# A change to a kernel

A Trainium2 kernel in Tile. Each change is traced through the code before it is run; then its result is given, and at the end why.

## The inputs

From the reference program:

~~~python
D_MODEL = 1024
BATCH = 1
SEQ = 256
DEPTH = 1
ATTN_HEADS = 6
ATTN_HEAD_DIM = 64
ATTN_WIDTH = ATTN_HEADS * ATTN_HEAD_DIM
MOBA_BLOCK = 256
MOBA_TOPK = 3
MOBA_QUERY_CHUNK = 64
SSD_HEADS = 6
SSD_HEAD_DIM = 64
SSD_WIDTH = SSD_HEADS * SSD_HEAD_DIM
SSD_GROUPS = 2
SSD_STATE = 128
SSD_CONV = 4
SSD_CHUNK = 128
XBC_WIDTH = SSD_WIDTH + 2 * SSD_GROUPS * SSD_STATE
POOL_WINDOWS = (2, 4, 8, 16)
POOL_GROUPS = len(POOL_WINDOWS)
POOL_GROUP_DIM = 64
POOL_WIDTH = POOL_GROUPS * POOL_GROUP_DIM
MIX_WIDTH = ATTN_WIDTH + SSD_WIDTH + POOL_WIDTH
IN_PROJ_WIDTH = 3 * ATTN_WIDTH + SSD_WIDTH + XBC_WIDTH + SSD_HEADS + POOL_WIDTH
FFN_HIDDEN = ((8 * D_MODEL // 3 + 255) // 256) * 256
NORM_EPS = 1e-6
NEG_INF = -1e30
CTX_LEN = 256
GRID_W = 64
N_HEADS = 8
HEAD_DIM = 64
D_ATTN = N_HEADS * 2 * HEAD_DIM
D_HYENA = D_MODEL
SHORT_CONV = 3
FILTER_EMB = 33
FILTER_ORDER = 64
DECAY_TARGET = 1e-2
FAST_DECAY_PCT = 0.3
SLOW_DECAY_PCT = 1.5
D_FF = 2816
ROPE_THETA = 10000.0
def setup_inputs(seed=0):
    out = dict(first_inputs(seed))
    for name, value in second_inputs(seed + 1).items():
        if name != "x":
            out[name + "_2"] = value
    return out
def setup_inputs(seed=0):
    import zlib
    import numpy as np
    out = dict(_drawn_inputs(seed))
    spreads = {}
    factors = {'conv_b': 3.688,
     'b_ada_2': 3.528,
     'norm_g_2': 4.758,
     'hy_conv_b_2': 8.0,
     'filt_b1_2': 6.502,
     'filt_b2_2': 5.885,
     'filt_b3_2': 4.794,
     'filt_freq_2': 8.0,
     'lambda_k1_2': 8.0,
     'subln_g_2': 8.0}
    for name, (base, spread) in spreads.items():
        noise = np.random.default_rng([zlib.crc32(name.encode()), seed]).standard_normal(out[name].shape)
        drawn = base * np.exp(spread * noise) if base else spread * noise
        out[name] = jnp.asarray(drawn.astype(out[name].dtype))
    for name, factor in factors.items():
        out[name] = (out[name] * factor).astype(out[name].dtype)
    return out
~~~

## The kernel

This version passes the check below. Parts that the changes do not touch are left out, as marked.

~~~python
import math
from contextlib import ExitStack
import numpy as np
import concourse.bass as bass
import concourse.tile as tile
import concourse.bacc as bacc
from concourse import mybir
from concourse.bass_utils import run_bass_kernel_spmd
F32 = mybir.dt.float32
F32R = mybir.dt.float32r
I32 = mybir.dt.int32
AF = mybir.ActivationFunctionType
OP = mybir.AluOpType
AX = mybir.AxisListType
T = 256
DM = 1024
HID1 = 2816
HID2 = 2816
EPS = 1e-6
# ... lines 20 to 38 left out
    def add(self, name, n):
        self.at[name] = (self.n, n)
        self.n += n
# ... lines 42 to 50 left out
def rows(v):
    v = np.asarray(v).reshape(1, -1)
    return np.broadcast_to(v, (128, v.shape[1]))
def pad128(v):
    out = np.zeros((128, 1), np.float32)
    out[:v.shape[0], 0] = v
    return out
# ... lines 58 to 66 left out
    for p0, n in groups:
# ... lines 68 to 70 left out
GRP1 = groups_of(HID1 // 256, 4)
GRP2 = groups_of(HID2 // 256, 4)
def const_tables():
# ... lines 74 to 140 left out
    dec = np.exp(arg.astype(np.float64)).astype(f32)
    t["decay"] = dec.reshape(2, 128, DM).transpose(1, 0, 2)
    return {k: np.ascontiguousarray(v.astype(np.float32)) for k, v in t.items()}
def prep(i):
    a = {}
    g = {k: np.asarray(v) for k, v in i.items()}
    a["x"] = np.ascontiguousarray(kblocks(g["x"][0].T))
    a["ctx"] = np.ascontiguousarray(kblocks(g["ctx_2"][0].T))
    p = {
        "norm_mix": cols(g["norm_mix"]), "norm_ffn": cols(g["norm_ffn"]),
        "norm_final": cols(g["norm_final"]), "norm_g": cols(g["norm_g_2"]), "b_ada": cols(g["b_ada_2"]),
# ... lines 152 to 159 stand in the diff
    a["params"] = np.ascontiguousarray(np.concatenate([p[k] for k in PARAMS.at], axis=1))
    a["cc"] = np.ascontiguousarray(np.stack([g["c_2"].reshape(-1), g["c_ctx_2"].reshape(-1)]))
    w_in = g["w_in"][0]
    colsel = np.concatenate([np.arange(WIN_START[n] + 128 * j, WIN_START[n] + 128 * j + 128) for n, j in WIN_BLOCKS])
    a["w_in"] = chunked(w_in[:, colsel])
    a["w_v0"] = np.ascontiguousarray(kblocks(w_in[:, 768:1024]))
    a["w_v1"] = np.ascontiguousarray(kblocks(np.concatenate([w_in[:, 1024:1152], w_in[:, 2432:2438]], axis=1)))
# ... lines 167 to 172 left out
    a["w_gu"] = chunked(g["w_gate_up"][0])
    a["w_dn"] = down_groups(g["w_down"][0], GRP1)
    a["w_ada"] = np.ascontiguousarray(g["w_ada_2"][0].T.reshape(72, 128, DM))
    for s in range(2):
        a[f"w_fi{s}"] = chunked(g["w_ff_in_2"][0, s])
        a[f"w_fo{s}"] = down_groups(g["w_ff_out_2"][0, s], GRP2)
    a["w_in2"] = chunked(g["w_in_2"][0])
    a["w_hy"] = chunked(g["w_hy_out_2"][0])
    a["w_da"] = chunked(g["w_da_out_2"][0])
# ... lines 182 to 189 stand in the diff
    nc = tc.nc
    V, S, P, PE = nc.vector, nc.scalar, nc.gpsimd, nc.tensor
    dbg = dbg or {}
    cst = ctx.enter_context(tc.tile_pool(name="cst", bufs=1))
    wp = ctx.enter_context(tc.tile_pool(name="wp", bufs=1))
    big = ctx.enter_context(tc.tile_pool(name="big", bufs=1))
    tmp = ctx.enter_context(tc.tile_pool(name="tmp", bufs=1))
    psp = ctx.enter_context(tc.tile_pool(name="psp", bufs=1, space=bass.MemoryType.PSUM))
    NB8 = 13
    def view(t, shape):
# ... lines 200 to 205 left out
        elif len(shape) == 4:
            v = v.rearrange("p (a b c) -> p a b c", a=shape[1], b=shape[2])
        elif len(shape) == 5:
            v = v.rearrange("p (a b c d) -> p a b c d", a=shape[1], b=shape[2], c=shape[3])
        return v
    def new(pool, cap, shape, dt, name, tag, bufs):
        return view(pool.tile([128, cap], dt, name=name, tag=tag, bufs=bufs), shape)
    def s8(name, shape, dt=F32):
        return new(big, 2048, shape, dt, name, "s8", NB8)
    def t2(name, shape, dt=F32):
# ... lines 216 to 221 stand in the diff
        return new(psp, 512, shape, F32, name, "mm", 4)
    def sm_ps(name, shape):
        return new(psp, 512, shape, F32, name, "sm", 4)
    def show(name, ap):
        if name in dbg:
            nc.sync.dma_start(dbg[name], ap)
    def f(ap):
        return ap.bitcast(F32)
    prm = cst.tile([128, PARAMS.n], F32, name="prm")
    nc.sync.dma_start(prm, A["params"])
    def pc(name, j=0, n=1):
        o, _ = PARAMS.at[name]
        return prm[:, o + j:o + j + n]
# ... lines 235 to 237 left out
    ident = cst.tile([128, 128], F32, name="ident")
# ... lines 239 to 247 left out
    ones = cst.tile([128, 128], F32, name="ones")
    V.memset(ones, 1.0)
    def split(src, hi, lo):
        S.copy(hi, src)
        V.tensor_tensor(lo, src, f(hi), op=OP.subtract)
    def chunk(src, kb, w):
        raw = new(wp, 2048, [128, kb, w], F32, "raw", "raw", 3)
        nc.sync.dma_start(raw, src)
        h0 = (kb + 1) // 2
        his, los = [], []
        for a, b in ((0, h0), (h0, kb)):
            hi = new(wp, 1024, [128, b - a, w], F32R, "whi", "whi", 4)
            lo = new(wp, 1024, [128, b - a, w], F32R, "wlo", "wlo", 4)
            split(raw[:, a:b], hi, lo)
            his.append(hi)
            los.append(lo)
        def get(k, c0, c1):
            i, kk = (0, k) if k < h0 else (1, k - h0)
            return his[i][:, kk, c0:c1], los[i][:, kk, c0:c1]
        return get
    def flat(name, off, kb, w=CHUNK):
        src = A[name]
# ... lines 270 to 273 left out
        PE.matmul(ps, wh, xh, start=first, stop=False)
        PE.matmul(ps, wh, xl, start=False, stop=False)
        PE.matmul(ps, wl, xh, start=False, stop=last)
# ... lines 277 to 279 left out
    def tm_block(ps, get, w, hh, hl, tb, ks):
        t0 = tb * 128
        for n, k in enumerate(ks):
            wh, wl = get(k, 0, w)
            xh, xl = hh(k)[:, t0:t0 + 128], hl(k)[:, t0:t0 + 128]
            PE.matmul(ps, xh, wh, start=n == 0, stop=False)
            PE.matmul(ps, xh, wl, start=False, stop=False)
            PE.matmul(ps, xl, wh, start=False, stop=n == len(ks) - 1)
    def kb_of(t):
        return lambda k: t[:, k, :]
    def rsqrt(y, m, n):
        mh = tiny("mh", [128, n])
        q = tiny("nq", [128, n])
        V.tensor_scalar(y.bitcast(I32), m.bitcast(I32), -0.5, 1597463007.0, op0=OP.mult, op1=OP.add)
        V.tensor_scalar(mh, m, -0.5, None, op0=OP.mult)
        for _ in range(3):
            V.tensor_tensor(q, y, y, op=OP.mult)
            V.tensor_tensor(q, q, mh, op=OP.mult)
            V.scalar_tensor_tensor(y, q, 1.5, y, op0=OP.add, op1=OP.mult)
    class Stat:
        def __init__(self, nm):
# ... lines 301 to 319 stand in the diff
            rsqrt(r, m, 2)
            return r
    def bcast_tok(r):
        ps = sm_ps("rb", [128, T])
        for j in range(2):
            b = t1("rbc", [128, 128])
            V.tensor_copy(b, r[:, j:j + 1].to_broadcast([128, 128]))
            PE.matmul(ps[:, j * 128:j * 128 + 128], b, ident, start=True, stop=True)
        return ps
    def norm_apply(src, rb, gcol, shift, hh, hl):
        for b in range(8):
            t = t1("nt", [128, T])
            V.scalar_tensor_tensor(t, src[:, b], gcol(b), rb, op0=OP.mult, op1=OP.mult)
            if shift is None:
                S.copy(hh[:, b], t)
                V.tensor_tensor(hl[:, b], t, f(hh[:, b]), op=OP.subtract)
            else:
                S.activation(hh[:, b], t, AF.Identity, bias=shift(b))
                V.scalar_tensor_tensor(hl[:, b], t, shift(b), f(hh[:, b]), op0=OP.add, op1=OP.subtract)
    def pair_new(nm):
        return s8(nm + "h", [128, 8, T], F32R), s8(nm + "l", [128, 8, T], F32R)
# ... lines 341 to 343 left out
    rb = bcast_tok(st.rstd())
    hh, hl = pair_new("hx")
    norm_apply(x, rb, lambda b: pc("norm_mix", b), None, hh, hl)
    K8 = list(range(8))
    HH, HL = kb_of(hh), kb_of(hl)
# ... lines 349 to 353 left out
    modc = cst.tile([128, 40], F32, name="modc")
    def wada(name, shape):
        return new(tmp, DM, shape, F32, name, "wada", 3)
    def ada(j0, j1):
        for c in range(j0, j1):
            w = wada("wada", [128, DM])
            nc.gpsimd.dma_start(w, A["w_ada"][c])
            if c < 40:
                jk = wada("jk", [128, DM])
                V.scalar_tensor_tensor(jk, w, 1.0, cc[:, 1], op0=OP.mult, op1=OP.mult, accum_out=modc[:, c:c + 1])
            V.scalar_tensor_tensor(w, w, 1.0, cc[:, 0], op0=OP.mult, op1=OP.mult, accum_out=mod[:, c:c + 1])
    xc = s8("xc", [128, 7, T])
    qk1 = s8("qk1", [128, 6, T])
# ... lines 367 to 374 stand in the diff
            src = ps[:, j]
            if nm == "xbc":
                t = t1("cv", [128, T])
                S.activation(t, src, AF.Identity, bias=pc("conv_b", i), scale=pc("conv_w", 3 * 7 + i))
                for k in range(3):
                    d = 3 - k
                    V.scalar_tensor_tensor(t[:, d:], src[:, :T - d], pc("conv_w", k * 7 + i), t[:, d:],
                                           op0=OP.mult, op1=OP.add)
                S.activation(xc[:, i], t, AF.Silu)
            elif nm == "q":
                S.mul(qk1[:, i], src, 0.125)
            elif nm == "k":
                S.copy(qk1[:, 3 + i], src)
            elif nm == "p":
                S.copy(pl[:, i, 16:], src)
            else:
                S.activation(z1[:, i], src, AF.Silu)
    def win_chunk(c):
        get = chunk(A["w_in"][c], 8, 256)
        ps = mm_ps("win", [128, 2, T])
# ... lines 395 to 420 stand in the diff
    S.activation(ab, ab, AF.Exp)
    den = tiny("den", [128, 2, 6])
    V.tensor_scalar(den, ab, 2.0, None, op0=OP.add)
    V.reciprocal(den, den)
    V.tensor_tensor(ab, ab, den, op=OP.mult)
    s2_ = tiny("s2", [128, 2, 6])
    V.tensor_tensor(s2_, ab, ab, op=OP.mult)
    pol = tiny("pol", [128, 2, 6])
    V.tensor_scalar(pol, s2_, 2.0 / 17, 2.0 / 15, op0=OP.mult, op1=OP.add)
    for kk in (13, 11, 9, 7, 5, 3, 1):
        V.tensor_tensor(pol, pol, s2_, op=OP.mult)
        V.tensor_scalar(pol, pol, 2.0 / kk, None, op0=OP.add)
    V.tensor_tensor(pol, pol, ab, op=OP.mult)
    dt = tiny("dt", [128, 2, 6])
    V.scalar_tensor_tensor(dt, dtr, 0.0, pol, op0=OP.max, op1=OP.add)
    al = tiny("al", [128, 6])
    S.activation(al, pc("a_log", 0, 6), AF.Exp)
    dta = tiny("dta", [128, 2, 6])
    V.scalar_tensor_tensor(dta, dt, -1.0, bc6(al), op0=OP.mult, op1=OP.mult)
    ps = sm_ps("acu", [128, 2, 6])
    for c in range(2):
        PE.matmul(ps[:, c], tri, dta[:, c], start=True, stop=True)
    acum = tiny("acum", [128, 2, 6])
    V.tensor_copy(acum, ps)
    ps = sm_ps("tot", [128, 6])
    PE.matmul(ps, ones, dta[:, 0], start=True, stop=True)
# ... lines 447 to 454 stand in the diff
            PE.transpose(ps[:, 2 * b:2 * b + 2].rearrange("p a c -> p (a c)"), xc[:, b, c * 128:c * 128 + 128], ident)
        V.tensor_tensor(xdt[c], ps, dt[:, c, :, None].to_broadcast([128, 6, 64]), op=OP.mult)
    V.tensor_tensor(xdd, xdt[0], dend[:, :, None].to_broadcast([128, 6, 64]), op=OP.mult)
    ps = sm_ps("bT", [128, 2, 128])
    for g in range(2):
        PE.transpose(ps[:, g], xc[:, 3 + g, 0:128], ident)
    bT = t1("bT", [128, 2, 128])
    S.copy(bT, ps)
    ps = sm_ps("stt", [128, 6, 64])
# ... lines 464 to 479 stand in the diff
            h = 2 * b + hh_
            g = h // 3
            o = 64 * hh_
            psa = sm_ps("psa", [128, 2, 128])
            for c in range(2):
# ... lines 485 to 532 stand in the diff
            h = 2 * b + hh_
            o = 64 * hh_
            sc = sm_ps("sc", [128, 3, 128])
            PE.matmul(sc[:, 0], qk1[o:o + 64, b, 0:128], qk1[o:o + 64, 3 + b, 0:128], start=True, stop=True)
            PE.matmul(sc[:, 1:3].rearrange("p a c -> p (a c)"), qk1[o:o + 64, b, 128:256], qk1[o:o + 64, 3 + b, :],
                      start=True, stop=True)
            sm = t2("sm", [128, 3, 128])
# ... lines 540 to 542 left out
            nm = tiny("nm", [128, 2])
            V.tensor_reduce(nm[:, 0:1], sm[:, 0], axis=AX.X, op=OP.max, negate=True)
            V.tensor_reduce(nm[:, 1:2], sm[:, 1:3].rearrange("p a c -> p (a c)"), axis=AX.X, op=OP.max, negate=True)
            ssum = tiny("ssum", [128, 2])
            S.activation(sm[:, 0], sm[:, 0], AF.Exp, bias=nm[:, 0:1], accum_out=ssum[:, 0:1])
            S.activation(sm[:, 1:3].rearrange("p a c -> p (a c)"), sm[:, 1:3].rearrange("p a c -> p (a c)"), AF.Exp,
                         bias=nm[:, 1:2], accum_out=ssum[:, 1:2])
            V.reciprocal(ssum, ssum)
            V.tensor_scalar(sm[:, 0], sm[:, 0], ssum[:, 0:1], None, op0=OP.mult)
            V.tensor_scalar(sm[:, 1:3], sm[:, 1:3], ssum[:, 1:2], None, op0=OP.mult)
            pt = sm_ps("pt", [128, 3, 128])
            for i in range(3):
                PE.transpose(pt[:, i], sm[:, i], ident)
            PT = t2("PT", [128, 3, 128])
            S.copy(PT, pt)
            PE.matmul(po[o:o + 64, :], v1[:, 0, h * 64:h * 64 + 64], PT[:, 0:2].rearrange("p a c -> p (a c)"),
# ... lines 559 to 572 stand in the diff
    V.tensor_tensor(A0[:, :, D], pl[:, :, D], pl[:, :, sh(1)], op=OP.add)
    V.tensor_tensor(A1[64:128, 0, D], A0[64:128, 0, D], A0[64:128, 0, sh(2)], op=OP.add)
    V.tensor_tensor(A1[:, 1, D], A0[:, 1, D], A0[:, 1, sh(2)], op=OP.add)
    V.tensor_copy(A1[0:64, 0, D], A0[0:64, 0, D])
    V.tensor_tensor(A0[:, 1, D], A1[:, 1, D], A1[:, 1, sh(4)], op=OP.add)
    V.tensor_tensor(A1[64:128, 1, D], A0[64:128, 1, D], A0[64:128, 1, sh(8)], op=OP.add)
    V.tensor_copy(A1[0:64, 1, D], A0[0:64, 1, D])
    V.tensor_tensor(A1[:, :, D], A1[:, :, D], pinv, op=OP.mult)
    V.tensor_tensor(A1[:, :, D], A1[:, :, D], pl[:, :, D], op=OP.subtract)
    for b in range(2):
        ps = sm_ps("pp", [128, T])
        PE.matmul(ps, pw[:, b], A1[:, b, D], start=True, stop=True)
# ... lines 585 to 589 left out
    CH, CL = kb_of(ch), kb_of(cl)
    for c in range(4):
        get = chunk(A["w_out"][c], 8, 256)
        ps = mm_ps("wo", [128, 2, T])
# ... lines 594 to 597 left out
    show("x1", x)
    rb = bcast_tok(st.rstd())
    hh, hl = pair_new("hf")
    norm_apply(x, rb, lambda b: pc("norm_ffn", b), None, hh, hl)
# ... lines 602 to 614 stand in the diff
        C2 = float(np.float32(int((2 * math.pi - C1) * 2 ** 20) / 2 ** 20))
# ... lines 616 to 698 stand in the diff
                fm_block(pg[:, ob], ga, ob * 128, SH, SL, K8)
            pu = mm_ps("pu", [128, 2, T])
            for ob in range(2):
# ... lines 702 to 717 stand in the diff
                return (lambda k: s_["hid"][k // 4][:, (k // 2) % 2, 0, k % 2],
                        lambda k: s_["hid"][k // 4][:, (k // 2) % 2, 1, k % 2])
            def dn(ss, c):
                get = chunk(flat(wdn, off + c * kb * 128 * 256, kb), kb, 256)
                for s_ in ss:
                    h_, l_ = gh(s_)
                    ps = mm_ps("pd", [128, 2, T])
                    for ob in range(2):
                        fm_block(ps[:, ob], get, ob * 128, h_, l_, list(range(kb)))
                    s_["sink"](ps, c, gi == 0, last)
            if last and tail:
                for s_ in streams:
                    for c in range(4):
                        dn([s_], c)
                    s_["done"]()
            else:
                for c in range(4):
                    dn(streams, c)
                if last:
                    for s_ in streams:
                        s_["done"]()
            off += kb * 128 * DM
            if hook:
                hook(gi)
    st1 = Stat("x")
    def sink1(ps, c, first, last):
# ... lines 744 to 747 left out
    def ada_next(n):
        j0, j1 = acc_[0], acc_[0] + n
        if n == 0:
            return
        ada(j0, j1)
        acc_[0] = j1
# ... lines 754 to 762 stand in the diff
        return lambda b: t[:, b:b + 1]
    def sh_col(m_, k):
        return lambda b: m_[:, 8 * k + b:8 * k + b + 1]
    def g_col(nm, m_, k, g_, half):
        t = cst.tile([128, 8], F32, name=nm)
        V.scalar_tensor_tensor(t, m_[:, 8 * k:8 * k + 8], 0.5 if half else 1.0, pc("norm_g", 8 * g_, 8),
                               op0=OP.mult, op1=OP.mult)
# ... lines 770 to 781 stand in the diff
        V.scalar_tensor_tensor(x[:, b], x[:, b], pc("norm_final", b), rb, op0=OP.mult, op1=OP.mult)
        if b % 2:
            stx.add(x[:, b - 1:b + 1])
    show("xs", x)
    rb = bcast_tok(stx.rstd())
    hh, hl = pair_new("h0")
    norm_apply(x, rb, a_col("Ax0", mod, 1, 0), sh_col(mod, 0), hh, hl)
    def post_norm(nm, acc, stat, cg, res, nstat):
        rb_ = bcast_tok(stat.rstd())
        for b in range(8):
            t = t1("pn", [128, T])
            V.scalar_tensor_tensor(t, acc[:, b], cg(b), rb_, op0=OP.mult, op1=OP.mult)
# ... lines 794 to 796 left out
    def ff_stream(nm, hh_, hl_, m_, gate, gpost, res, nstat):
        acc = s8("fo" + nm, [128, 8, T])
        stat = Stat(nm)
        def sink(ps, c, first, last):
            d = acc[:, 2 * c:2 * c + 2]
            if first:
                S.copy(d, ps)
            else:
                V.tensor_tensor(d, d, ps, op=OP.add)
            if last:
                stat.add(d)
        def done():
            cg = g_col("cg" + nm + str(gate), m_, gate, gpost, True)
            post_norm(nm, acc, stat, cg, res, nstat)
# ... lines 811 to 817 stand in the diff
    hh, hl = pair_new("hm")
    norm_apply(x, rb, a_col("Ax2", mod, 4, 2), sh_col(mod, 3), hh, hl)
    rb = bcast_tok(st2c.rstd())
    hch, hcl = pair_new("hmc")
    norm_apply(cx, rb, a_col("Ac2", modc, 4, 2), sh_col(modc, 3), hch, hcl)
    HH, HL, CHH, CHL = kb_of(hh), kb_of(hl), kb_of(hch), kb_of(hcl)
    lam = tiny("lam", [128, 2])
    lj = t1("lj", [128, 64])
    for i in range(2):
        V.scalar_tensor_tensor(lj, pc("lam", 128 * i, 64), 1.0, pc("lam", 128 * i + 64, 64), op0=OP.mult, op1=OP.mult,
                               accum_out=lam[:, i:i + 1])
    S.activation(lam, lam, AF.Exp)
    nlam = cst.tile([128, 1], F32, name="nlam")
    V.scalar_tensor_tensor(nlam, lam[:, 0:1], -1.0, lam[:, 1:2], op0=OP.mult, op1=OP.add)
    V.tensor_scalar(nlam, nlam, LAM_INIT, None, op0=OP.subtract)
    sg = cst.tile([128, 128], F32, name="sg8")
    V.tensor_scalar(sg, pc("subln", 0, 128), 1.0 - LAM_INIT, None, op0=OP.mult)
    def rotate(dst, src):
# ... lines 836 to 838 left out
        V.tensor_tensor(dst, src, rope[:, None, 0, :].to_broadcast([128, 2, T]), op=OP.mult)
        V.tensor_tensor(dst, dst, sw, op=OP.add)
    qf = s8("qf", [128, 8, T])
    kx = s8("kx", [128, 8, T])
    kc = s8("kc", [128, 8, T])
    vx = s8("vx", [128, 2, DM])
    vc = s8("vc", [128, 2, DM])
    for c in range(4):
        get = chunk(A["w_in2"][12 + c], 8, 256)
        ps = mm_ps("pq", [128, 2, T])
        for ob in range(2):
            fm_block(ps[:, ob], get, ob * 128, HH, HL, K8)
# ... lines 851 to 857 stand in the diff
            fm_block(ps[:, ob], get, ob * 128, HH, HL, K8)
        t = t2("qs", [128, 2, T])
        S.copy(t, ps)
        rotate(kx[:, 2 * c:2 * c + 2], t)
        ps = mm_ps("pkc", [128, 2, T])
# ... lines 863 to 881 stand in the diff
                qs = slice(qb * 128, qb * 128 + 128)
                pts = []
                nm = tiny("nm", [128, 2])
                sm2 = tiny("sm2", [128, 2])
                for mp in range(2):
                    r_ = slice(64 * mp, 64 * mp + 64)
                    sc = sm_ps("dsc", [128, 512])
                    PE.matmul(sc[:, 0:256], qf[r_, h, qs], kx[r_, h, :], start=True, stop=True)
                    PE.matmul(sc[:, 256:512], qf[r_, h, qs], kc[r_, h, :], start=True, stop=True)
                    V.tensor_reduce(nm[:, mp:mp + 1], sc, axis=AX.X, op=OP.max, negate=True)
                    e = t2("e", [128, 512])
                    S.activation(e, sc, AF.Exp, bias=nm[:, mp:mp + 1], accum_out=sm2[:, mp:mp + 1])
# ... lines 894 to 910 left out
                S.activation(jk, po, AF.Square, accum_out=ss[:, c:c + 1])
        V.tensor_scalar(ss, ss, 1.0 / 128, EPS, op0=OP.mult, op1=OP.add)
        rr = tiny("rr", [128, 8])
        rsqrt(rr, ss, 8)
        for h2 in range(2):
            ps = sm_ps("oT", [128, 2, T])
            for hi_ in range(2):
                hl_ = 2 * h2 + hi_
                h = 4 * hg + hl_
                for qb in range(2):
                    c = hl_ * 2 + qb
                    V.scalar_tensor_tensor(o[:, qb, h], o[:, qb, h], rr[:, c:c + 1], sg, op0=OP.mult, op1=OP.mult)
# ... lines 923 to 930 stand in the diff
        S.activation(dst, src, AF.Identity, bias=pc("hy_b", blk), scale=pc("hy_w", 24 + blk))
        V.scalar_tensor_tensor(dst[:, 1:], src[:, :T - 1], pc("hy_w", blk), dst[:, 1:], op0=OP.mult, op1=OP.add)
        V.scalar_tensor_tensor(dst[:, :T - 1], src[:, 1:], pc("hy_w", 48 + blk), dst[:, :T - 1],
                               op0=OP.mult, op1=OP.add)
    def hy_chunk(c):
        get = chunk(A["w_in2"][c], 8, 256)
        ps = mm_ps("pz", [128, 2, T])
        for ob in range(2):
            fm_block(ps[:, ob], get, ob * 128, HH, HL, K8)
        return ps
    for c in range(4):
        ps = hy_chunk(4 + c)
        for ob in range(2):
            conv3(u[:, 2 * c + ob], ps[:, ob], 8 + 2 * c + ob)
        ps = hy_chunk(8 + c)
# ... lines 946 to 950 left out
        ps = hy_chunk(c)
# ... lines 952 to 956 left out
    tf = tb8[:, 0:1024].rearrange("p (a b) -> p a b", a=2)
# ... lines 958 to 961 left out
    for tb in range(2):
# ... lines 963 to 968 left out
    for qc in range(4):
        cs = slice(qc * 256, qc * 256 + 256)
# ... lines 971 to 983 left out
        V.tensor_tensor(ta, pim, KB, op=OP.mult)
        V.tensor_tensor(sp[:, 0:2], sp[:, 0:2], ta, op=OP.subtract)
        V.tensor_tensor(sp[:, 2:4], pre, KB, op=OP.mult)
        tb_ = t2("tb", [128, 2, 256])
# ... lines 988 to 990 left out
        for c in range(2):
            blk = 2 * qc + c
            ps = sm_ps("yfm", [128, T])
            for i in range(4):
                PE.matmul(ps, sp[:, i, c * 128:c * 128 + 128], ti[:, i], start=i == 0, stop=i == 3)
            t = t1("yt", [128, T])
            S.activation(t, ps, AF.Copy, scale=fs[:, blk:blk + 1])
            V.scalar_tensor_tensor(t, u[:, blk], pc("hy_bias", blk), t, op0=OP.mult, op1=OP.add)
# ... lines 999 to 1005 stand in the diff
    for i, base in ((0, 28), (1, 24)):
        for c in range(4):
            get = chunk(A["w_in2"][base + c], 8, 256)
            ps = mm_ps("pgt", [128, 2, T])
            for ob in range(2):
                fm_block(ps[:, ob], get, ob * 128, HH, HL, K8)
            S.activation(th[i][:, 2 * c:2 * c + 2], ps, AF.Tanh, scale=0.5)
    for c in range(4):
        get = chunk(A["w_da"][c], 8, 256)
        ps = mm_ps("pda", [128, 2, T])
# ... lines 1016 to 1018 left out
        V.scalar_tensor_tensor(d, d, 1.0, ps, op0=OP.add, op1=OP.mult)
# ... lines 1020 to 1022 left out
        ps = mm_ps("phy", [128, 2, T])
# ... lines 1024 to 1026 left out
        V.scalar_tensor_tensor(d, d, 1.0, ps, op0=OP.add, op1=OP.mult)
# ... lines 1028 to 1035 left out
        ps = mm_ps("pwo", [128, 2, T])
# ... lines 1037 to 1043 left out
    rb = bcast_tok(st3.rstd())
    hh, hl = pair_new("h1")
# ... lines 1046 to 1049 left out
def kernel(**inputs):
    arrays = prep(inputs)
    nc = bacc.Bacc("TRN2", target_bir_lowering=False, num_devices=1)
    A = {}
    feed = {}
    for k, v in arrays.items():
        nm = "in_" + k + "_dram"
        A[k] = nc.dram_tensor(nm, v.shape, F32, kind="ExternalInput").ap()
# ... lines 1058 to 1064 left out
~~~

## The check

Each version is built for the chip and then run in the instruction-level simulator with its race detector on. The run must end, and the outputs must be finite and agree with the reference within bounds. A version can fail by a data race, a semaphore race, a deadlock, NaN or inf, wrong values, a read of memory that it has not written, or a refusal by the build. The simulator fills memory that was never written with NaN and refuses most reads of bytes that still belong to an earlier tile. Tile gives a tile its slot at its first write; tiles of one tag take their slots in the order in which the code first writes them, while other ready work may be reordered; a deadlock over slots is found when the kernel is built.

## Change 1, to the kernel above

~~~diff
--- before.py
+++ after.py
@@ -152,8 +152,8 @@
         "conv_w": cols(g["conv_w"]), "conv_b": cols(g["conv_b"]), "ssd_norm": cols(g["ssd_norm"]),
         "pool_scale": cols(g["pool_scale"]), "d_skip": cols(np.repeat(g["d_skip"].reshape(-1), 64)),
         "hy_w": cols(g["hy_conv_w_2"]), "hy_b": cols(g["hy_conv_b_2"]), "hy_bias": cols(g["hy_bias_2"]),
-        "fb1": pad128(g["filt_b1_2"][0]), "fb2": pad128(g["filt_b2_2"][0]), "fb3": pad128(g["filt_b3_2"][0]),
-        "ffreq": pad128(g["filt_freq_2"][0]), "dt_bias": rows(g["dt_bias"]), "a_log": rows(g["a_log"]),
+        "fb1": pad128(g["filt_b1_2"][0]), "fb2": pad128(g["filt_b2_2"][0]), "fb3": pad128(np.tile(g["filt_b3_2"][0], 2)),
+        "ffreq": pad128(np.tile(g["filt_freq_2"][0], 2)), "dt_bias": rows(g["dt_bias"]), "a_log": rows(g["a_log"]),
         "lam": rows(np.concatenate([g["lambda_q1_2"], g["lambda_k1_2"], g["lambda_q2_2"], g["lambda_k2_2"]], axis=1)),
         "subln": rows(g["subln_g_2"]),
     }
@@ -182,8 +182,8 @@
     a["w_o"] = chunked(g["w_o_2"][0])
     a["fw1"] = np.ascontiguousarray(g["filt_w1_2"][0])
     a["fw2"] = np.ascontiguousarray(g["filt_w2_2"][0])
-    a["fw3"] = np.ascontiguousarray(g["filt_w3_2"][0])
-    a["fw4"] = np.ascontiguousarray(g["filt_w4_2"][0])
+    a["fw3"] = np.ascontiguousarray(np.concatenate([g["filt_w3_2"][0]] * 2, axis=1))
+    a["fw4"] = np.ascontiguousarray(np.concatenate([g["filt_w4_2"][0][:, :DM], g["filt_w4_2"][0][:, DM:]], axis=0))
     a.update(const_tables())
     return a
 def body(ctx, tc, A, out, dbg=None):
@@ -216,6 +216,8 @@
         return new(tmp, 512, shape, dt, name, "t2", 8)
     def t1(name, shape, dt=F32):
         return new(tmp, 256, shape, dt, name, "t1", 6)
+    def stat_acc(name):
+        return new(tmp, 256, [128, T], F32, name, "stat", 2)
     def tiny(name, shape):
         return new(tmp, 16, shape, F32, name, "tiny", 16)
     def mm_ps(name, shape):
@@ -301,19 +303,18 @@
             self.acc = None
             self.nm = nm
         def add(self, src):
+            sq = t2("sq" + self.nm, [128, 2, T])
+            S.activation(sq, src, AF.Square)
             if self.acc is None:
-                self.acc = t2("ac" + self.nm, [128, 2, T])
-                S.activation(self.acc, src, AF.Square)
+                self.acc = stat_acc("ac" + self.nm)
+                V.tensor_tensor(self.acc, sq[:, 0], sq[:, 1], op=OP.add)
             else:
-                sq = t2("sq" + self.nm, [128, 2, T])
-                S.activation(sq, src, AF.Square)
-                V.tensor_tensor(self.acc, self.acc, sq, op=OP.add)
+                V.tensor_tensor(self.acc, self.acc, sq[:, 0], op=OP.add)
+                V.tensor_tensor(self.acc, self.acc, sq[:, 1], op=OP.add)
         def rstd(self, n=DM):
             ps = sm_ps("st", [128, 2])
             for j in range(2):
-                for i in range(2):
-                    PE.matmul(ps[:, j:j + 1], self.acc[:, i, j * 128:j * 128 + 128], ones[:, 0:1],
-                              start=i == 0, stop=i == 1)
+                PE.matmul(ps[:, j:j + 1], self.acc[:, j * 128:j * 128 + 128], ones[:, 0:1], start=True, stop=True)
             m = tiny("m", [128, 2])
             V.tensor_scalar(m, ps, 1.0 / n, EPS, op0=OP.mult, op1=OP.add)
             r = tiny("r", [128, 2])
@@ -367,8 +368,9 @@
     vz1 = s8("vz1", [128, 6 * T])
     v1 = vz1[:, 0:768].rearrange("p (b c) -> p b c", b=2)
     z1 = vz1[:, 768:1536].rearrange("p (b c) -> p b c", b=3)
-    pl = s8("pl", [128, 2, 16 + T])
-    V.memset(pl[:, :, 0:16], 0.0)
+    plm = s8("plm", [128, 3, 2, 16 + T])
+    pl = plm[:, 0]
+    V.memset(plm[:, :, :, 0:16], 0.0)
     dtr = tiny("dtr", [128, 2, 6])
     def evac_win(ps, items):
         for j, (nm, i) in enumerate(items):
@@ -395,26 +397,20 @@
         for ob in range(2):
             fm_block(ps[:, ob], get, ob * 128, HH, HL, K8)
         evac_win(ps, WIN_BLOCKS[2 * c:2 * c + 2])
-    for c in range(2):
-        win_chunk(c)
-    getv = chunk(A["w_v1"], 8, 134)
-    ps = mm_ps("pv1", [128, 2, 134])
-    for tb in range(2):
-        tm_block(ps[:, tb], getv, 134, HH, HL, tb, K8)
-    S.copy(v1[:, :, 256:384], ps[:, :, 0:128])
-    V.tensor_copy(dtr, ps[:, :, 128:134])
-    getv = chunk(A["w_v0"], 8, 256)
-    win_chunk(2)
-    ps = mm_ps("pv0", [128, 2, 256])
-    for tb in range(2):
-        tm_block(ps[:, tb], getv, 256, HH, HL, tb, K8)
-    S.copy(v1[:, :, 0:256], ps)
-    for c in range(3, 9):
-        win_chunk(c)
-    ch, cl = pair_new("cat")
+    def v_chunk(nm, w):
+        getv = chunk(A[nm], 8, w)
+        ps = mm_ps("p" + nm, [128, 2, w])
+        for tb in range(2):
+            tm_block(ps[:, tb], getv, w, HH, HL, tb, K8)
+        return ps
     def bc6(ap):
         return ap[:, None, :].to_broadcast([128, 2, 6])
-    V.tensor_tensor(dtr, dtr, bc6(pc("dt_bias", 0, 6)), op=OP.add)
+    for c in range(3):
+        win_chunk(c)
+    ps = v_chunk("w_v1", 134)
+    S.copy(v1[:, :, 256:384], ps[:, :, 0:128])
+    V.tensor_tensor(dtr, ps[:, :, 128:134], bc6(pc("dt_bias", 0, 6)), op=OP.add)
+    win_chunk(3)
     ab = tiny("ab", [128, 2, 6])
     V.tensor_scalar(ab, dtr, -1.0, None, op0=OP.mult)
     V.tensor_tensor(ab, ab, dtr, op=OP.min)
@@ -447,8 +443,11 @@
     dend = tiny("dend", [128, 6])
     V.tensor_tensor(dend, ps, acum[:, 0], op=OP.subtract)
     S.activation(dend, dend, AF.Exp)
-    xdt = t2("xdt0", [128, 6, 64]), t2("xdt1", [128, 6, 64])
-    xdd = t2("xdd", [128, 6, 64])
+    ssb = s8("ssb", [128, 2048])
+    xdt = [ssb[:, 384 * i:384 * i + 384].rearrange("p (a b) -> p a b", a=6) for i in range(2)]
+    xdd = ssb[:, 768:1152].rearrange("p (a b) -> p a b", a=6)
+    prev = ssb[:, 1152:1536].rearrange("p (a b) -> p a b", a=6)
+    GT = ssb[:, 1536:2048].rearrange("p (a b) -> p a b", a=4)
     for c in range(2):
         ps = sm_ps("xT", [128, 6, 64])
         for b in range(3):
@@ -464,16 +463,13 @@
     for g in range(2):
         PE.matmul(ps[:, 3 * g:3 * g + 3].rearrange("p a c -> p (a c)"), bT[:, g],
                   xdd[:, 3 * g:3 * g + 3].rearrange("p a c -> p (a c)"), start=True, stop=True)
-    prev = t2("prev", [128, 6, 64])
     S.copy(prev, ps)
     ps = sm_ps("G", [128, 4, 128])
     for g in range(2):
         for c in range(2):
             PE.matmul(ps[:, 2 * g + c], xc[:, 3 + g, c * 128:c * 128 + 128], xc[:, 5 + g, c * 128:c * 128 + 128],
                       start=True, stop=True)
-    GT = t2("GT", [128, 4, 128])
     S.copy(GT, ps)
-    ys = s8("ys", [128, 3, T])
     for b in range(3):
         psy = sm_ps("psy", [128, T])
         for hh_ in range(2):
@@ -485,48 +481,23 @@
                 db = t1("db", [128, 128])
                 V.tensor_copy(db, dta[:, c, h:h + 1].to_broadcast([128, 128]))
                 PE.matmul(psa[:, c], db, tri, start=True, stop=True)
-            ea = t1("ea", [128, 128])
-            S.activation(ea, psa[:, 1], AF.Exp)
-            cea = t1("cea", [128, 128])
-            V.tensor_tensor(cea, ea, xc[:, 5 + g, 128:256], op=OP.mult)
-            M = t1("M", [128, 2, 128])
+            M = t2("M", [128, 3, 128])
+            S.activation(M[:, 2], psa[:, 1], AF.Exp)
+            V.tensor_tensor(M[:, 2], M[:, 2], xc[:, 5 + g, 128:256], op=OP.mult)
             for c in range(2):
                 V.scalar_tensor_tensor(M[:, c], psa[:, c], acum[:, c, h:h + 1], smask, op0=OP.subtract, op1=OP.add)
-            S.activation(M, M, AF.Exp)
-            V.tensor_tensor(M, M, GT[:, 2 * g:2 * g + 2], op=OP.mult)
+            S.activation(M[:, 0:2], M[:, 0:2], AF.Exp)
+            V.tensor_tensor(M[:, 0:2], M[:, 0:2], GT[:, 2 * g:2 * g + 2], op=OP.mult)
             PE.matmul(psy[o:o + 64, 0:128], xdt[0][:, h], M[:, 0], start=True, stop=True)
             PE.matmul(psy[o:o + 64, 128:256], xdt[1][:, h], M[:, 1], start=True, stop=False)
-            PE.matmul(psy[o:o + 64, 128:256], prev[:, h], cea, start=False, stop=True)
-        V.scalar_tensor_tensor(ys[:, b], xc[:, b], pc("d_skip", b), psy, op0=OP.mult, op1=OP.add)
-    V.tensor_tensor(ys, ys, z1, op=OP.mult)
-    gsel = cst.tile([128, 3, 2], F32, name="gsel")
-    V.memset(gsel, 0.0)
-    V.memset(gsel[:, 0, 0:1], 1.0)
-    V.memset(gsel[0:64, 1, 0:1], 1.0)
-    V.memset(gsel[64:128, 1, 1:2], 1.0)
-    V.memset(gsel[:, 2, 1:2], 1.0)
-    sq = wada("ysq", [128, 3, T])
-    S.activation(sq, ys, AF.Square)
-    ps = sm_ps("gst", [128, 2, 2])
-    for tb in range(2):
-        for b in range(3):
-            PE.matmul(ps[:, tb], sq[:, b, tb * 128:tb * 128 + 128], gsel[:, b], start=b == 0, stop=b == 2)
-    m = tiny("m", [128, 2, 2])
-    V.tensor_scalar(m, ps, 1.0 / 192, EPS, op0=OP.mult, op1=OP.add)
-    r = tiny("r", [128, 2, 2])
-    rsqrt(r.rearrange("p a b -> p (a b)"), m.rearrange("p a b -> p (a b)"), 4)
-    rbs = []
-    for tb in range(2):
-        RB = t2("RB", [128, 2, 192])
-        V.tensor_copy(RB, r[:, tb, :, None].to_broadcast([128, 2, 192]))
-        rbs.append(RB.rearrange("p a b -> p (a b)"))
-    for b in range(3):
-        ps = sm_ps("rbg", [128, T])
-        for tb in range(2):
-            PE.matmul(ps[:, tb * 128:tb * 128 + 128], rbs[tb][:, b * 128:b * 128 + 128], ident, start=True, stop=True)
-        t = t1("nt", [128, T])
-        V.scalar_tensor_tensor(t, ys[:, b], pc("ssd_norm", b), ps, op0=OP.mult, op1=OP.mult)
-        split(t, ch[:, 3 + b], cl[:, 3 + b])
+            PE.matmul(psy[o:o + 64, 128:256], prev[:, h], M[:, 2], start=False, stop=True)
+        V.scalar_tensor_tensor(xc[:, b], xc[:, b], pc("d_skip", b), psy, op0=OP.mult, op1=OP.add)
+    win_chunk(4)
+    win_chunk(5)
+    win_chunk(6)
+    ps = v_chunk("w_v0", 256)
+    S.copy(v1[:, :, 0:256], ps)
+    ch, cl = pair_new("cat")
     for b in range(3):
         po = sm_ps("po", [128, T])
         for hh_ in range(2):
@@ -559,14 +530,44 @@
                       start=True, stop=False)
             PE.matmul(po[o:o + 64, 128:256], v1[:, 1, h * 64:h * 64 + 64], PT[:, 2], start=False, stop=True)
         split(po, ch[:, b], cl[:, b])
-    pinv = new(tmp, 512, [128, 2, T], F32, "pinv", "pinv", 1)
+    win_chunk(7)
+    win_chunk(8)
+    gsel = cst.tile([128, 3, 2], F32, name="gsel")
+    V.memset(gsel, 0.0)
+    V.memset(gsel[:, 0, 0:1], 1.0)
+    V.memset(gsel[0:64, 1, 0:1], 1.0)
+    V.memset(gsel[64:128, 1, 1:2], 1.0)
+    V.memset(gsel[:, 2, 1:2], 1.0)
+    ys = z1
+    sq = wada("ysq", [128, 3, T])
+    for b in range(3):
+        V.tensor_tensor(ys[:, b], xc[:, b], z1[:, b], op=OP.mult)
+        S.activation(sq[:, b], ys[:, b], AF.Square)
+    ps = sm_ps("gst", [128, 2, 2])
+    for tb in range(2):
+        for b in range(3):
+            PE.matmul(ps[:, tb], sq[:, b, tb * 128:tb * 128 + 128], gsel[:, b], start=b == 0, stop=b == 2)
+    m = tiny("m", [128, 2, 2])
+    V.tensor_scalar(m, ps, 1.0 / 192, EPS, op0=OP.mult, op1=OP.add)
+    r = tiny("r", [128, 2, 2])
+    rsqrt(r.rearrange("p a b -> p (a b)"), m.rearrange("p a b -> p (a b)"), 4)
+    rbs = []
+    for tb in range(2):
+        RB = t2("RB", [128, 2, 192])
+        V.tensor_copy(RB, r[:, tb, :, None].to_broadcast([128, 2, 192]))
+        rbs.append(RB.rearrange("p a b -> p (a b)"))
+    for b in range(3):
+        ps = sm_ps("rbg", [128, T])
+        for tb in range(2):
+            PE.matmul(ps[:, tb * 128:tb * 128 + 128], rbs[tb][:, b * 128:b * 128 + 128], ident, start=True, stop=True)
+        t = t1("nt", [128, T])
+        V.scalar_tensor_tensor(t, ys[:, b], pc("ssd_norm", b), ps, op0=OP.mult, op1=OP.mult)
+        split(t, ch[:, 3 + b], cl[:, 3 + b])
+    pinv = t2("pinv", [128, 2, T])
     nc.gpsimd.dma_start(pinv, A["pinv"])
     pw = cst.tile([128, 2, 128], F32, name="pw")
     nc.gpsimd.dma_start(pw, A["pool_w"])
-    pm = s8("pm", [128, 2, 2, 16 + T])
-    A0, A1 = pm[:, 0], pm[:, 1]
-    V.memset(A0[:, :, 0:16], 0.0)
-    V.memset(A1[:, :, 0:16], 0.0)
+    A0, A1 = plm[:, 1], plm[:, 2]
     D = slice(16, 16 + T)
     def sh(n):
         return slice(16 - n, 16 + T - n)
@@ -602,13 +603,13 @@
     kscr = nc.dram_tensor("kscr", [128, 5, DM], F32, kind="Internal").ap()
     fs = cst.tile([128, 8], F32, name="fsum")
     def hyena_filter():
-        zf = new(tmp, 512, [33, T], F32, "zf", "pinv", 1)
+        zf = t1("zf", [33, T])
         nc.gpsimd.dma_start(zf, A["zfeat"])
-        fw = tmp.tile([64, 3, 64], F32, name="fw", tag="fw", bufs=1)
+        fw = t1("fw", [64, 4, 64])
         nc.gpsimd.dma_start(fw[0:33, 0], A["fw1"])
         nc.gpsimd.dma_start(fw[:, 1], A["fw2"])
-        nc.gpsimd.dma_start(fw[:, 2], A["fw3"])
-        fw4 = s8("fw4", [64, 2 * DM])
+        nc.gpsimd.dma_start(fw[:, 2:4].rearrange("p a b -> p (a b)"), A["fw3"])
+        fw4 = wada("fw4", [128, DM])
         nc.gpsimd.dma_start(fw4, A["fw4"])
         cur, kk = zf, 33
         C1 = 6.28125
@@ -616,83 +617,74 @@
         C3 = float(2 * math.pi - C1 - C2)
         MAGIC = 12582912.0
         for l in range(3):
-            ps = sm_ps("fm", [64, T])
-            PE.matmul(ps, fw[0:kk, l], cur[0:kk], start=True, stop=True)
-            y = t1("fy", [64, T])
-            V.tensor_scalar(y, ps, pc(("fb1", "fb2", "fb3")[l])[0:64], pc("ffreq")[0:64], op0=OP.add, op1=OP.mult)
-            n = t1("fn", [64, T])
+            M_ = 128 if l == 2 else 64
+            wl_ = fw[0:kk, 2:4].rearrange("p a b -> p (a b)") if l == 2 else fw[0:kk, l]
+            ps = sm_ps("fm", [M_, T])
+            PE.matmul(ps, wl_, cur[0:kk], start=True, stop=True)
+            y = t1("fy", [M_, T])
+            V.tensor_scalar(y, ps, pc(("fb1", "fb2", "fb3")[l])[0:M_], pc("ffreq")[0:M_], op0=OP.add, op1=OP.mult)
+            n = t1("fn", [M_, T])
             V.tensor_scalar(n, y, 1.0 / (2 * math.pi), MAGIC, op0=OP.mult, op1=OP.add)
             V.tensor_scalar(n, n, MAGIC, None, op0=OP.subtract)
             for cst_ in (C1, C2, C3):
                 V.scalar_tensor_tensor(y, n, -cst_, y, op0=OP.mult, op1=OP.add)
             V.tensor_scalar(y, y, 3.1415925, -3.1415925, op0=OP.min, op1=OP.max)
-            nx = t1("fx", [64, T])
+            nx = t1("fx", [M_, T])
             S.activation(nx, y, AF.Sin)
             cur, kk = nx, 64
-        dec = s8("dec", [128, 2, DM])
-        nc.gpsimd.dma_start(dec, A["decay"])
-        fsm = s8("fsm", [128, 2, DM])
-        fdf = s8("fdf", [128, 2, DM])
         tf = s8("tf", [128, 2, 512 + 256])
         nc.gpsimd.dma_start(tf[:, :, 0:512], A["dftf"])
         nc.gpsimd.dma_start(tf[:, :, 512:768], A["dftk"])
-        fab = s8("fab", [128, 2, DM])
-        for tb in range(2):
-            for hf in range(2):
-                cs = slice(hf * 512, hf * 512 + 512)
-                pf = sm_ps("pf", [128, 512])
-                PE.matmul(pf, cur[:, tb * 128:tb * 128 + 128], fw4[:, hf * 512:hf * 512 + 512], start=True, stop=True)
-                pb = sm_ps("pb", [128, 512])
-                PE.matmul(pb, cur[:, tb * 128:tb * 128 + 128], fw4[:, DM + hf * 512:DM + hf * 512 + 512],
-                          start=True, stop=True)
-                a = t2("fa", [128, 512])
-                b = t2("fb", [128, 512])
-                V.tensor_tensor(a, pf, dec[:, tb, cs], op=OP.mult)
-                V.tensor_tensor(b, pb, dec[:, tb, cs], op=OP.mult)
-                if tb == 0:
-                    V.memset(b[0:1, :], 0.0)
-                V.tensor_tensor(fsm[:, tb, cs], a, b, op=OP.add)
-                V.tensor_tensor(fdf[:, tb, cs], a, b, op=OP.subtract)
-                S.activation(a, a, AF.Abs)
-                S.activation(b, b, AF.Abs)
-                V.tensor_tensor(fab[:, tb, cs], a, b, op=OP.add)
-        psn = sm_ps("psn", [128, 8])
-        for c in range(8):
-            for tb in range(2):
-                PE.matmul(psn[:, c:c + 1], fab[:, tb, c * 128:c * 128 + 128], ones[:, 0:1], start=tb == 0, stop=tb == 1)
-        V.tensor_scalar(fs, psn, EPS, None, op0=OP.add)
-        V.reciprocal(fs, fs)
         for hf in range(2):
             cs = slice(hf * 512, hf * 512 + 512)
+            fsd = s8("fsd", [128, 2, 2, 512])
+            fab = []
+            for tb in range(2):
+                dec = t2("dec", [128, 512])
+                nc.gpsimd.dma_start(dec, A["decay"][:, tb, cs])
+                pf = sm_ps("pf", [128, 512])
+                PE.matmul(pf, cur[0:64, tb * 128:tb * 128 + 128], fw4[0:64, cs], start=True, stop=True)
+                pb = sm_ps("pb", [128, 512])
+                PE.matmul(pb, cur[64:128, tb * 128:tb * 128 + 128], fw4[64:128, cs], start=True, stop=True)
+                a = t2("fa", [128, 512])
+                V.tensor_tensor(a, pf, dec, op=OP.mult)
+                V.tensor_tensor(dec, pb, dec, op=OP.mult)
+                if tb == 0:
+                    V.memset(dec[0:1, :], 0.0)
+                V.tensor_tensor(fsd[:, 0, tb], a, dec, op=OP.add)
+                V.tensor_tensor(fsd[:, 1, tb], a, dec, op=OP.subtract)
+                S.activation(a, a, AF.Abs)
+                S.activation(dec, dec, AF.Abs)
+                V.tensor_tensor(a, a, dec, op=OP.add)
+                fab.append(a)
+            psn = sm_ps("psn", [128, 4])
+            for c in range(4):
+                for tb in range(2):
+                    PE.matmul(psn[:, c:c + 1], fab[tb][:, c * 128:c * 128 + 128], ones[:, 0:1],
+                              start=tb == 0, stop=tb == 1)
+            fsh = fs[:, 4 * hf:4 * hf + 4]
+            V.tensor_scalar(fsh, psn, EPS, None, op0=OP.add)
+            V.reciprocal(fsh, fsh)
             for o in range(4):
                 ps = sm_ps("ks", [128, 512])
-                mms = []
+                lt = (tf[:, :, 0:128], tf[:, :, 128:256], tf[:, :, 512:640], tf[:, :, 384:512])[o]
                 for tb in range(2):
-                    if o < 2:
-                        mms.append((tf[:, tb, o * 128:o * 128 + 128], fsm[:, tb, cs]))
-                    elif o == 2:
-                        mms.append((tf[:, tb, 512:640], fdf[:, tb, cs]))
-                    else:
-                        mms.append((tf[:, tb, 384:512], fdf[:, tb, cs]))
-                for n, (l_, r_) in enumerate(mms):
-                    PE.matmul(ps, l_, r_, start=n == 0, stop=n == len(mms) - 1)
+                    PE.matmul(ps, lt[:, tb], fsd[:, o // 2, tb], start=tb == 0, stop=tb == 1)
                 kt = t2("kt", [128, 512])
                 S.copy(kt, ps)
                 nc.gpsimd.dma_start(kscr[:, o, cs], kt)
                 if o == 0:
-                    kd = t2("kd", [128, 512])
-                    V.tensor_copy(kd, kt)
                     ps = sm_ps("ke", [128, 512])
                     for tb in range(2):
-                        PE.matmul(ps, tf[:, tb, 640:768], fsm[:, tb, cs], start=tb == 0, stop=tb == 1)
-                    V.tensor_copy(kd[0:1], ps[0:1])
-                    nc.gpsimd.dma_start(kscr[:, 4, cs], kd)
+                        PE.matmul(ps, tf[:, tb, 640:768], fsd[:, 0, tb], start=tb == 0, stop=tb == 1)
+                    V.tensor_copy(kt[0:1], ps[0:1])
+                    nc.gpsimd.dma_start(kscr[:, 4, cs], kt)
     hyena_filter()
     show("fs", fs)
     def up_pair(streams, wname, npairs, p, hid, q):
         ga = chunk(A[wname][p], 8, 256)
         ua = chunk(A[wname][npairs + p], 8, 256)
-        for s_ in streams:
+        for s_ in (streams[::-1] if p == 0 else streams):
             SH, SL = s_["h"]
             pg = mm_ps("pg", [128, 2, T])
             for ob in range(2):
@@ -702,16 +694,20 @@
                 fm_block(pu[:, ob], ua, ob * 128, SH, SL, K8)
             a = t2("sg", [128, 2, T])
             S.activation(a, pg, AF.Silu)
-            V.tensor_tensor(a, a, pu, op=OP.mult)
+            ins = V.tensor_tensor(a, a, pu, op=OP.mult)
             t = s_["hid"][q // 2]
             split(a, t[:, q % 2, 0], t[:, q % 2, 1])
-    def ffn(streams, wup, wdn, npairs, groups, hook=None, tail=False):
+        return ins
+    def ffn(streams, wup, wdn, npairs, groups, each=None, hook=None, tail=False):
         off = 0
         for gi, (p0, n) in enumerate(groups):
             for s_ in streams:
                 s_["hid"] = [s8("hid", [128, 2, 2, 2, T], F32R) for _ in range((n + 1) // 2)]
             for q in range(n):
-                up_pair(streams, wup, npairs, p0 + q, None, q)
+                ins = up_pair(streams, wup, npairs, p0 + q, None, q)
+                if each:
+                    with tc.issue_after(ins.ins):
+                        each(p0 + q)
             last = gi == len(groups) - 1
             kb = 2 * n
             def gh(s_):
@@ -754,9 +750,6 @@
         V.tensor_tensor(mod[:, j0:j1], mod[:, j0:j1], pc("b_ada", j0, n), op=OP.add)
         if j1 <= 40:
             V.tensor_tensor(modc[:, j0:j1], modc[:, j0:j1], pc("b_ada", j0, n), op=OP.add)
-    ffn([dict(h=(kb_of(hh), kb_of(hl)), sink=sink1, done=lambda: None)], "w_gu", "w_dn", HID1 // 256, GRP1,
-        lambda gi: ada_next((8, 8, 0)[gi]))
-    show("x2", x)
     def a_col(nm, m_, sc_, g_):
         t = cst.tile([128, 8], F32, name=nm)
         V.scalar_tensor_tensor(t, m_[:, 8 * sc_:8 * sc_ + 8], 1.0, pc("norm_g", 8 * g_, 8), op0=OP.add, op1=OP.mult)
@@ -770,12 +763,16 @@
         return lambda b: t[:, b:b + 1]
     cx = s8("ctx", [128, 8, T])
     nc.gpsimd.dma_start(cx, A["ctx"])
-    stc = Stat("c")
-    for b in range(4):
-        stc.add(cx[:, 2 * b:2 * b + 2])
-    rb = bcast_tok(stc.rstd())
     hch, hcl = pair_new("hc")
-    norm_apply(cx, rb, a_col("Ac0", modc, 1, 0), sh_col(modc, 0), hch, hcl)
+    def ctx_norm():
+        stc = Stat("c")
+        for b in range(4):
+            stc.add(cx[:, 2 * b:2 * b + 2])
+        rb_ = bcast_tok(stc.rstd())
+        norm_apply(cx, rb_, a_col("Ac0", modc, 1, 0), sh_col(modc, 0), hch, hcl)
+    ffn([dict(h=(kb_of(hh), kb_of(hl)), sink=sink1, done=lambda: None)], "w_gu", "w_dn", HID1 // 256, GRP1,
+        each=lambda p: ada_next(2 if p < 8 else 0), hook=lambda gi: ctx_norm() if gi == 1 else None)
+    show("x2", x)
     rb = bcast_tok(st1.rstd())
     stx = Stat("x")
     for b in range(8):
@@ -811,7 +808,7 @@
         return dict(h=(kb_of(hh_), kb_of(hl_)), sink=sink, done=done)
     st2x, st2c = Stat("x"), Stat("c")
     ffn([ff_stream("x", hh, hl, mod, 2, 1, x, st2x), ff_stream("c", hch, hcl, modc, 2, 1, cx, st2c)],
-        "w_fi0", "w_fo0", HID2 // 256, GRP2, lambda gi: ada_next((12, 12, 0)[gi]), tail=True)
+        "w_fi0", "w_fo0", HID2 // 256, GRP2, each=lambda p: ada_next(3 if p < 8 else 4), hook=None, tail=True)
     show("xs1", x)
     show("cs1", cx)
     rb = bcast_tok(st2x.rstd())
@@ -851,7 +848,7 @@
         t = t2("qs", [128, 2, T])
         S.mul(t, ps, 0.125)
         rotate(qf[:, 2 * c:2 * c + 2], t)
-    for c in range(4):
+    def k_proj(c):
         get = chunk(A["w_in2"][16 + c], 8, 256)
         ps = mm_ps("pk", [128, 2, T])
         for ob in range(2):
@@ -863,19 +860,16 @@
         for ob in range(2):
             fm_block(ps[:, ob], get, ob * 128, CHH, CHL, K8)
         S.copy(kc[:, 2 * c:2 * c + 2], ps)
-    for c in range(4):
+    def v_proj(c):
         get = chunk(A["w_in2"][20 + c], 8, 256)
         for (a, b, d) in ((HH, HL, vx), (CHH, CHL, vc)):
             ps = mm_ps("pv", [128, 2, 256])
             for tb in range(2):
                 tm_block(ps[:, tb], get, 256, a, b, tb, K8)
             S.copy(d[:, :, c * 256:c * 256 + 256], ps)
-    show("qf", qf)
-    show("kc", kc)
-    show("vc", vc)
     o = s8("o", [128, 2, 8, 128])
     oh, ol = pair_new("oo")
-    for hg in range(2):
+    def heads(hg):
         ss = tiny("ss", [128, 8])
         for h in range(4 * hg, 4 * hg + 4):
             for qb in range(2):
@@ -923,8 +917,12 @@
                     PE.transpose(ps[:, hi_, qb * 128:qb * 128 + 128], o[:, qb, h], ident)
             h = 4 * hg + 2 * h2
             split(ps, oh[:, h:h + 2], ol[:, h:h + 2])
+    for hg in range(2):
+        for c in (2 * hg, 2 * hg + 1):
+            k_proj(c)
+            v_proj(c)
+        heads(hg)
     show("oh", f(oh))
-    ada_next(16)
     u = s8("u", [128, 8, T])
     x0 = s8("x0", [128, 8, T])
     def conv3(dst, src, blk):
@@ -999,7 +997,6 @@
             V.tensor_tensor(t, t, x0[:, blk], op=OP.mult)
             split(t, yh[:, blk], yl[:, blk])
     show("yh", f(yh))
-    ada_next(16)
     show("mod", mod)
     show("modc", modc)
     th = [s8("thd", [128, 8, T]), s8("thh", [128, 8, T])]
~~~

### Trace

1. Inventory, in diff order.
 - prep: fb3 and ffreq tiled to 128 rows, fw3 doubled to [64,128], fw4 stacked to [128,1024].
 - New tag "stat" (2 slots, 256 columns). `Stat` folds its accumulator to [128,T].
 - `plm` [128,3,2,272] replaces pl and pm.
 - Mixer reordered: `v_chunk`, `ssb` carved for xdt/xdd/prev/GT, M as [128,3,128] in t2, results written into `xc`, ys = z1, pinv in t2.
 - Hyena filter: zf and fw in t1, fw4 in wada, per-half fsd, fab and psn.
 - ffn: new `each` argument under `tc.issue_after`, reversed streams at p == 0.
 - `ada_next` now paced from `each`, `ctx_norm` run by a hook.
 - k_proj, v_proj and heads interleaved. Both `ada_next(16)` lines removed.

2. Shapes in prep. `np.tile(filt_b3[0], 2)` has 128 entries, so `pad128` fills the column. At l = 2, `wl_` is fw[0:64, 2:4] viewed as 64x128 and cur has 64 rows, so ps is [128,T]. The DMA into fw[:, 2:4] writes all 128 columns. At l = 0 only rows 0:33 are read, which are the rows that fw1 wrote. pc(...)[0:64] still sees the original values. This agrees.

3. Is the 64:128 half legal? `PE.matmul(pb, cur[64:128, ...], fw4[64:128, cs])` starts both operands at partition 64, and pb is a tile apart from pf. The Trainium skill's TensorE page places the row tile by the operands' start partition, 0/32/64/96, and warns about two row tiles writing one bank. Here pf and pb are two live "sm" tiles, so the banks differ.

4. Stat. The first add writes acc = sq0 + sq1, the next ones add both halves, and rstd makes one matmul per token half. The sum is the former one. Could two slots be too few? In the second ffn with tail, stream x runs its dn and done first: stat x, its rstd, then st2x. Then stat c takes the free slot, and after its rstd st2c takes the slot that stat c leaves. At most two are live. In ffn 1, `ctx_norm` runs at gi == 1, while st1 is first written at gi == 2. No slot cycle.

5. Mixer views. ssb: 768 + 384 + 384 + 512 = 2048 columns, exactly the tile. plm: 3*2*272 = 1632 columns, and the memset covers the 16-column heads of all three. M needs 384 of 512 columns. `xc[:, b]` is overwritten only after the transposes of block b, and G and the exponent product read blocks 3 to 6, which nothing overwrites. The order of WIN_BLOCKS is left out, so whether xbc lies wholly in chunks 0 to 3 cannot be read here. It would fit 7 xbc blocks, then 6 of q/k within chunks through 6, then z and p.

6. Filter slots. t1 holds zf, fw, fy, fn, fx on the first layer, five of six. On later layers zf is released. t2 holds dec and fa for two tb values, then kt. `V.tensor_copy(kt[0:1], ps[0:1])` follows the DMA that reads kt, and Tile tracks that write-after-read. fsd is 2048 columns.

7. s8 in the interleaved attention. hch and hcl now live into the second half: hh, hl, hch, hcl, qf, kx, kc, vx, vc, o, oh, ol make 12. If x is an s8 tile (its line is left out) that gives 13, which NB8 = 13 holds. heads(0) reads kx, kc, vx, vc heads 0 to 3, which c = 0, 1 wrote, and heads(1) follows c = 2, 3. No shortage shows.

8. Reversed streams at p == 0: each stream has its own "h" and "hid" list, so only the order changes. With fo x, fo c, four hid, x, cx, cc and two pairs, 13 slots are live.

9. Now the count of modulation columns. `ada(j0, j1)` is what writes `mod[:, c:c + 1]`, and w_ada has 72 blocks (`reshape(72, 128, DM)`). Before, the calls are (8, 8, 0), (12, 12, 0), 16 and 16: 16 + 24 + 32 = 72, so acc_ starts at 0 and any further hidden call would run past block 71.
 After, the pairs are 2816/256 = 11, p = 0..10.
 - ffn 1: `ada_next(2 if p < 8 else 0)`. First p = 0 gives 0:2, p = 7 gives 14:16, and p = 8..10 return on n == 0. Sum 16.
 - ffn 2: `ada_next(3 if p < 8 else 4)`. p = 0 gives 16:19, p = 7 gives 37:40, p = 8 gives 40:44, p = 10 gives 48:52. Sum 36.
 Total 52. No call straddles 40, so the modc condition holds.

10. Who writes columns 52:72? Both remaining calls appear as deleted lines, `-    ada_next(16)` after show("oh") and after show("yh"), and no hunk adds another. Does `each` run twice for two streams? In ffn it stands after `up_pair(streams, ...)`, once per q, so no. Could the last ffn do it? Its lines are left out and unchanged, and the old signature had no `each`. By the count in step 9 the old code had reached 72 before it, so a hidden call cannot supply twenty more.

11. Are 52:72 read? The order of the columns shows in the uses: shift 0, scale 1, gate 2, then `a_col("Ax2", mod, 4, 2)` and `sh_col(mod, 3)`. The printed `pair_new("h1")` begins the last feed-forward, whose call lines are left out; the pattern gives shift 48:56, scale 56:64, gate 64:72. The nine groups of eight are all weights of the model, so that norm and gate must come from them. Earlier uses stay in order: Ac0 in `ctx_norm` needs modc 8:16, ready after p = 7 in group 1; Ax2 needs mod 24:40, ready by p = 7 of ffn 2; group 5 (40:48) is ready at p = 9.

12. What do those bytes hold? mod's declaration is left out. The sibling `modc = cst.tile([128, 40], ...)` has no memset, and columns of mod are made by accum_out, which needs none. A bufs=1 pool tile is not laid over older data, so the unwritten columns carry the simulator's NaN fill. The first reading instruction is the last scale or shift, before post_norm of the final stage. Should mod be zeroed in an unseen line, the result would instead be wrong values.

13. Weighing. Slots, banks and shapes close on the printed lines. The certain fault on every schedule is the missing twenty columns: mod[:, 52:72] is read with no producer. The read of unwritten memory is met first; NaN in the output would be its consequence, and wrong values the lesser alternative. The forecast is a failure by an uninitialised read.

Verdict before the run: it reads memory that it has not written, or goes out of bounds (chance of passing: 6 in 100).

### Result

The version read memory that it had not written, or went out of bounds.

~~~text
RuntimeError: Attempt to read data for sbuf tensor mod_166 (id: 36) accessed memory that's uninitialized
~~~

## Trying a fix

Steps 9 and 10 found it. The message's tensor mod_166 is `mod`. Of its 72 columns the `each` calls fill 16 + 36 = 52, and the two deleted `ada_next(16)` lines leave 52:72 without a writer. A repair must supply exactly 20, each before it is read.

~~~diff
--- before.py
+++ after.py
@@ -924,4 +924,5 @@
         heads(hg)
     show("oh", f(oh))
+    ada_next(20)
     u = s8("u", [128, 8, T])
     x0 = s8("x0", [128, 8, T])
~~~

The call runs `ada(52, 72)` and adds `b_ada`, so the total is 16 + 36 + 20 = 72, no block is read past the end, and columns below 40 and `modc` stay untouched. It uses one "wada" tile per column, where the older version also called it, so no slot cycle is likely. The remaining risk is wrong values or a race in the rewritten mixer or filter, which the read of `mod` could have hidden. Chance of passing: 88 in 100.

The patched version passed the check.

The run confirms the cure: with all 72 columns computed nothing reads `mod` unwritten, and the rewritten mixer and filter passed with it. The patched version was not run on a chip. gives up a part of the change, since 20 columns are again asked for in one call, written after the heads. Larger counts in the second ffn's `each` would be another place, keeping a call boundary at column 40. The placement before `pair_new("h1")` rests partly on left-out lines.

## Why change 1 failed

The rule is in the code: each column of `mod` exists only once `ada(j0, j1)` has written it through `accum_out=mod[:, c:c + 1]`, and `w_ada` holds 72 blocks. Before the change the two `ada_next(16)` calls supplied the last 32 of them.

The reading instruction is not named; likely it is the modulation of the last feed-forward, in lines left out.

A chip would be harmed too (not run): nothing computes those shifts, scales and gates, so whatever SBUF held would be used in their place.

The trace in hindsight. The forecast was right. Step 3 credits the warning about two row tiles in one bank to the TensorE page, while it stands on the PSUM page of the Trainium skill.

Steps 9 and 10 decided it, and they hold.

Step 11 placed the reader by the pattern of groups, and step 12 left `mod`'s declaration open, since both sets of lines are left out. The message settles the second doubt: `mod` was not zeroed, so the read itself stopped the run. It does not name the reader. Step 12 also puts one reason too widely: a pool with `bufs=1` gives its slot again to a later tile of the same tag, so one buffer alone does not show that a tile lies over no older data.

Step 5 on the order of `WIN_BLOCKS` and step 7 on whether `x` is an s8 tile rested on unseen lines. The patched version keeps both arrangements, so neither fails the check. No second fault showed.

To carry over. When work that fills a table column by column is spread over new loop trips and its old calls are deleted, sum the counts over every trip and compare the total with the table's width and the highest column read.
